# Forgetting-attention pipeline reworked so that one unit handles both heads of a pair, with new step pacing

A Trainium2 kernel in Tile, reviewed for correctness before it was run.

## The reference

~~~python
import jax, jax.numpy as jnp
from jax import lax
import numpy as np
D_MODEL = 2048
BATCH = 1
SEQ = 512
DEPTH = 1
CHUNK = 64
EPS = 1e-6
MIX_WIDTH = D_MODEL
SSD_HEAD_DIM = 64
SSD_INNER = MIX_WIDTH // 2
SSD_HEADS = SSD_INNER // SSD_HEAD_DIM
SSD_GROUPS = 2
SSD_STATE = 128
SSD_CONV = 4
SSD_CONV_DIM = SSD_INNER + 2 * SSD_GROUPS * SSD_STATE
FOX_HEAD_DIM = 64
FOX_INNER = MIX_WIDTH - SSD_INNER
FOX_HEADS = FOX_INNER // FOX_HEAD_DIM
Q_BLOCK = 128
PEER_HEADS = 8
PEER_N_KEYS = 128
PEER_N_EXPERTS = PEER_N_KEYS * PEER_N_KEYS
PEER_KEY_DIM = 256
PEER_TOPK = 16
PEER_TOKEN_BLOCK = 128
IN_SPLITS = (SSD_INNER, SSD_CONV_DIM, SSD_HEADS, FOX_INNER, FOX_INNER, FOX_INNER, FOX_HEADS)
IN_PROJ_DIM = sum(IN_SPLITS)
kernel_name = "hymba_ssd_fox_peer_block"
def rmsnorm(x, w):
    xf = x.astype(jnp.float32)
    xf = xf * lax.rsqrt(jnp.mean(xf * xf, axis=-1, keepdims=True) + EPS)
    return (xf * w.astype(jnp.float32)).astype(x.dtype)
def ssd_chunked(xs, dt, A, Bm, Cm):
    b, l = xs.shape[:2]
    nc = l // CHUNK
    R = SSD_HEADS // SSD_GROUPS
    x = xs.astype(jnp.float32).reshape(b, nc, CHUNK, SSD_GROUPS, R, SSD_HEAD_DIM)
    dtc = dt.reshape(b, nc, CHUNK, SSD_GROUPS, R)
    Bc = Bm.astype(jnp.float32).reshape(b, nc, CHUNK, SSD_GROUPS, SSD_STATE)
    Cc = Cm.astype(jnp.float32).reshape(b, nc, CHUNK, SSD_GROUPS, SSD_STATE)
    a = dtc * A.reshape(SSD_GROUPS, R)
    a_cum = jnp.cumsum(a, axis=2)
    xdt = x * dtc[..., None]
    seg = a_cum[:, :, :, None] - a_cum[:, :, None]
    tri = jnp.tril(jnp.ones((CHUNK, CHUNK), dtype=bool))[None, None, :, :, None, None]
    L = jnp.exp(jnp.where(tri, seg, -jnp.inf))
    cb = jnp.einsum('bctgn,bcsgn->bctsg', Cc, Bc)
    y_diag = jnp.einsum('bctsg,bctsgr,bcsgrp->bctgrp', cb, L, xdt)
    decay_states = jnp.exp(a_cum[:, :, -1:] - a_cum)
    states = jnp.einsum('bcsgn,bcsgr,bcsgrp->bcgrpn', Bc, decay_states, xdt)
    chunk_decay = jnp.exp(a_cum[:, :, -1])
    def step(h, inp):
        s_c, d_c = inp
        return h * d_c[..., None, None] + s_c, h
    h0 = jnp.zeros((b, SSD_GROUPS, R, SSD_HEAD_DIM, SSD_STATE), jnp.float32)
    _, prev = lax.scan(step, h0, (jnp.moveaxis(states, 1, 0), jnp.moveaxis(chunk_decay, 1, 0)))
    prev = jnp.moveaxis(prev, 0, 1)
    y_off = jnp.einsum('bctgn,bcgrpn,bctgr->bctgrp', Cc, prev, jnp.exp(a_cum))
    return (y_diag + y_off).reshape(b, l, SSD_HEADS, SSD_HEAD_DIM)
def ssd_group(z, xbc, dt_raw, conv_w, conv_b, dt_bias, a_log, d_skip, ssd_norm_w):
    b, l = z.shape[:2]
    xbc = lax.conv_general_dilated(
        xbc, conv_w[:, None, :], window_strides=(1,), padding=[(SSD_CONV - 1, 0)],
        dimension_numbers=('NWC', 'WIO', 'NWC'), feature_group_count=SSD_CONV_DIM) + conv_b
    xbc = jax.nn.silu(xbc)
    xs, Bm, Cm = jnp.split(xbc, [SSD_INNER, SSD_INNER + SSD_GROUPS * SSD_STATE], axis=-1)
    xs = xs.reshape(b, l, SSD_HEADS, SSD_HEAD_DIM)
    Bm = Bm.reshape(b, l, SSD_GROUPS, SSD_STATE)
    Cm = Cm.reshape(b, l, SSD_GROUPS, SSD_STATE)
    dt = jax.nn.softplus(dt_raw.astype(jnp.float32) + dt_bias.astype(jnp.float32))
    A = -jnp.exp(a_log.astype(jnp.float32))
    y = ssd_chunked(xs, dt, A, Bm, Cm)
    y = y + d_skip.astype(jnp.float32)[:, None] * xs.astype(jnp.float32)
    y = y.reshape(b, l, SSD_INNER) * jax.nn.silu(z.astype(jnp.float32))
    y = y.reshape(b, l, SSD_GROUPS, SSD_INNER // SSD_GROUPS)
    y = y * lax.rsqrt(jnp.mean(y * y, axis=-1, keepdims=True) + EPS)
    y = y.reshape(b, l, SSD_INNER) * ssd_norm_w.astype(jnp.float32)
    return y.astype(z.dtype)
def fox_group(q, k, v, f_raw, fox_f_bias):
    b, l = q.shape[:2]
    q = q.reshape(b, l, FOX_HEADS, FOX_HEAD_DIM) * (FOX_HEAD_DIM ** -0.5)
    k = k.reshape(b, l, FOX_HEADS, FOX_HEAD_DIM)
    v = v.reshape(b, l, FOX_HEADS, FOX_HEAD_DIM)
    log_f = jax.nn.log_sigmoid(f_raw.astype(jnp.float32) + fox_f_bias.astype(jnp.float32))
    cum = jnp.transpose(jnp.cumsum(log_f, axis=1), (0, 2, 1))
    outs = []
    for i in range(l // Q_BLOCK):
        qs, qe = i * Q_BLOCK, (i + 1) * Q_BLOCK
        s = jnp.einsum('bqhd,bkhd->bhqk', q[:, qs:qe], k[:, :qe]).astype(jnp.float32)
        s = s + cum[:, :, qs:qe, None] - cum[:, :, None, :qe]
        mask = (qs + jnp.arange(Q_BLOCK))[:, None] >= jnp.arange(qe)[None, :]
        p = jax.nn.softmax(jnp.where(mask, s, -jnp.inf), axis=-1)
        outs.append(jnp.einsum('bhqk,bkhd->bqhd', p.astype(v.dtype), v[:, :qe]))
    return jnp.concatenate(outs, axis=1).reshape(b, l, FOX_INNER)
def peer(h, wq, k1, k2, u, v):
    b, l, d = h.shape
    t = h.reshape(-1, d)
    T = t.shape[0]
    q = (t @ wq).reshape(T, PEER_HEADS, 2, PEER_KEY_DIM // 2)
    s1 = jnp.einsum('thd,hnd->thn', q[:, :, 0], k1).astype(jnp.float32)
    s2 = jnp.einsum('thd,hnd->thn', q[:, :, 1], k2).astype(jnp.float32)
    v1, i1 = lax.top_k(s1, PEER_TOPK)
    v2, i2 = lax.top_k(s2, PEER_TOPK)
    cand = (v1[..., :, None] + v2[..., None, :]).reshape(T, PEER_HEADS, PEER_TOPK * PEER_TOPK)
    cand_idx = (i1[..., :, None] * PEER_N_KEYS + i2[..., None, :]).reshape(T, PEER_HEADS, PEER_TOPK * PEER_TOPK)
    sc, pos = lax.top_k(cand, PEER_TOPK)
    idx = jnp.take_along_axis(cand_idx, pos, axis=-1)
    g = jax.nn.softmax(sc, axis=-1).astype(t.dtype)
    def block(args):
        tb, ib, gb = args
        act = jax.nn.gelu(jnp.einsum('thkd,td->thk', u[ib], tb), approximate=False)
        return jnp.einsum('thk,thkd->td', gb * act, v[ib])
    nb = T // PEER_TOKEN_BLOCK
    out = lax.map(block, (t.reshape(nb, PEER_TOKEN_BLOCK, d),
                          idx.reshape(nb, PEER_TOKEN_BLOCK, PEER_HEADS, PEER_TOPK),
                          g.reshape(nb, PEER_TOKEN_BLOCK, PEER_HEADS, PEER_TOPK)))
    return out.reshape(b, l, d)
def setup_inputs(seed: int = 0) -> dict:
    key = jax.random.key(seed)
    ks = jax.random.split(key, 20)
    f32 = jnp.float32
    nrm = lambda k, shape: jax.random.normal(k, shape, f32)
    dt0 = jnp.exp(jax.random.uniform(ks[5], (SSD_HEADS,), f32, np.log(1e-3), np.log(1e-1)))
    return {
        "x": nrm(ks[0], (BATCH, SEQ, D_MODEL)),
        "ln1_w": 1.0 + 0.02 * nrm(ks[1], (D_MODEL,)),
        "w_in": nrm(ks[2], (D_MODEL, IN_PROJ_DIM)) * D_MODEL ** -0.5,
        "conv_w": nrm(ks[3], (SSD_CONV, SSD_CONV_DIM)) * SSD_CONV ** -0.5,
        "conv_b": 0.02 * nrm(ks[4], (SSD_CONV_DIM,)),
        "dt_bias": dt0 + jnp.log(-jnp.expm1(-dt0)),
        "a_log": jnp.log(jax.random.uniform(ks[6], (SSD_HEADS,), f32, 1.0, 16.0)),
        "d_skip": 1.0 + 0.1 * nrm(ks[7], (SSD_HEADS,)),
        "ssd_norm_w": 1.0 + 0.02 * nrm(ks[8], (SSD_INNER,)),
        "fox_f_bias": jnp.linspace(1.0, 6.0, FOX_HEADS, dtype=f32) + 0.1 * nrm(ks[9], (FOX_HEADS,)),
        "w_out": nrm(ks[10], (MIX_WIDTH, D_MODEL)) * MIX_WIDTH ** -0.5,
        "ln2_w": 1.0 + 0.02 * nrm(ks[11], (D_MODEL,)),
        "peer_wq": nrm(ks[12], (D_MODEL, PEER_HEADS * PEER_KEY_DIM)) * D_MODEL ** -0.5,
        "peer_k1": nrm(ks[13], (PEER_HEADS, PEER_N_KEYS, PEER_KEY_DIM // 2)) * (PEER_KEY_DIM // 2) ** -0.5,
        "peer_k2": nrm(ks[14], (PEER_HEADS, PEER_N_KEYS, PEER_KEY_DIM // 2)) * (PEER_KEY_DIM // 2) ** -0.5,
        "peer_u": nrm(ks[15], (PEER_N_EXPERTS, D_MODEL)) * D_MODEL ** -0.5,
        "peer_v": nrm(ks[16], (PEER_N_EXPERTS, D_MODEL)) * PEER_HEADS ** -0.5,
        "lnf_w": 1.0 + 0.02 * nrm(ks[17], (D_MODEL,)),
    }
def reference(x, ln1_w, w_in, conv_w, conv_b, dt_bias, a_log, d_skip, ssd_norm_w,
              fox_f_bias, w_out, ln2_w, peer_wq, peer_k1, peer_k2, peer_u, peer_v, lnf_w):
    split_at = [int(s) for s in np.cumsum(IN_SPLITS)[:-1]]
    for _ in range(DEPTH):
        h = rmsnorm(x, ln1_w)
        proj = h @ w_in
        z, xbc, dt_raw, q, k, v, f_raw = jnp.split(proj, split_at, axis=-1)
        y_ssd = ssd_group(z, xbc, dt_raw, conv_w, conv_b, dt_bias, a_log, d_skip, ssd_norm_w)
        y_fox = fox_group(q, k, v, f_raw, fox_f_bias)
        x = x + jnp.concatenate([y_ssd, y_fox], axis=-1) @ w_out
        x = x + peer(rmsnorm(x, ln2_w), peer_wq, peer_k1, peer_k2, peer_u, peer_v)
    return rmsnorm(x, lnf_w)
_drawn_inputs = setup_inputs
def setup_inputs(seed=0):
    import zlib
    import numpy as np
    out = dict(_drawn_inputs(seed))
    spreads = {}
    factors = {'ssd_norm_w': 8.366, 'lnf_w': 22.492, 'ln2_w': 14.494}
    for name, (base, spread) in spreads.items():
        noise = np.random.default_rng([zlib.crc32(name.encode()), seed]).standard_normal(out[name].shape)
        drawn = base * np.exp(spread * noise) if base else spread * noise
        out[name] = __import__('jax').numpy.asarray(drawn.astype(out[name].dtype))
    for name, factor in factors.items():
        out[name] = (out[name] * factor).astype(out[name].dtype)
    return out
~~~

## The kernel before

This version passed the check below.

Parts that the change does not touch are left out, as marked.

~~~python
from contextlib import ExitStack
import numpy as np
import concourse.bass as bass
import concourse.tile as tile
from concourse import mybir
from concourse.masks import make_identity
F32 = mybir.dt.float32
F32R = mybir.dt.float32r
BF16 = mybir.dt.bfloat16
U32 = mybir.dt.uint32
AF = mybir.ActivationFunctionType
OP = mybir.AluOpType
AX = mybir.AxisListType
PSUM = bass.MemoryType.PSUM
DRAM = bass.MemoryType.DRAM
P = 128
T = 512
NT = 4
D = 2048
KC = 16
EPS = 1e-6
H = 16
HD = 64
PH = 8
TOPK = 16
NE = 16384
DT = 3
DN = DT * P
X = 32
XS = P // X
TD = DN - X
GB = 8
HB = GB // 2
TG = 32
NTG = -(-TD // TG)
NEG = -3.0e38
LATE = 9
G_FIRST = 0.9
G_LAST = 0.9
LAG = 2
SIDE0 = -8.0
SIDE = 0.65
CAND = [16, 8, 5, 4, 3, 2, 2, 2] + [1] * 8
COFF = [int(s) for s in np.cumsum([0] + CAND)]
NCAND = COFF[-1]
B_DTF, B_SSD, B_QK, NWT = 0, 1, 13, 29
def bcast(ap, offset, dims):
    return bass.AP(tensor=ap.tensor, offset=ap.offset + offset, ap=[[0, P]] + dims)
class K:
# ... lines 50 to 52 left out
    def pool(self, es, name, bufs=1, space=None, **kw):
# ... lines 54 to 57 left out
        return es.enter_context(self.tc.tile_pool(name=name, bufs=bufs, **kw))
    def wload(self, src, shape, eng):
        nc = self.nc
        br, bh, bl = self.w_bufs
        raw = self.wp.tile(shape, F32, name="w_raw", tag="w_raw", bufs=br)
        nc.sync.dma_start(raw, src)
        hi = self.wp.tile(shape, F32R, name="w_hi", tag="w_hi", bufs=bh)
        lo = self.wp.tile(shape, F32R, name="w_lo", tag="w_lo", bufs=bl)
# ... lines 66 to 79 left out
    def project_t(self, src, Th, Tl, slot=None, engines=None):
        nc = self.nc
        ps = self.pp.tile([P, T], F32, name="mm", tag="mm", bufs=4)
# ... lines 83 to 89 left out
    def project_n(self, src, Th, Tl, slot=None):
        nc = self.nc
        ps = [self.pp.tile([P, 512], F32, name="mm", tag="mm", bufs=4) for _ in range(NT)]
# ... lines 93 to 101 left out
    def rstd(self, pool, ss, n, w, tag):
        nc = self.nc
        v = pool.tile([P, w], F32, name="rs_v", tag=tag + "v", bufs=2)
        r = pool.tile([P, w], F32, name="rs_r", tag=tag + "r", bufs=2)
        q = pool.tile([P, w], F32, name="rs_q", tag=tag + "q", bufs=2)
# ... lines 107 to 113 left out
    def to_T(self, src, t, Th, Tl, k0=0, n=KC):
        nc = self.nc
        for b in range(0, n, 4):
            tp = self.pp.tile([P, 4, P], F32, name="tp", tag="tp", bufs=2)
# ... lines 118 to 122 left out
    def lnrow(self, w):
        r = self.bp.tile([P, D], F32, name="lnrow", tag="lnrow", bufs=1)
        self.nc.sync.dma_start(r, bcast(w, 0, [[1, D]]))
        return r
    def new_T(self):
        return (self.tpool.tile([P, KC, T], F32R, name="T_hi", tag="T_hi", bufs=1),
                self.tpool.tile([P, KC, T], F32R, name="T_lo", tag="T_lo", bufs=1))
# ... lines 130 to 161 left out
    def consts(self):
        nc, io, cp, fc = self.nc, self.io, self.cp, self.fc
        self.ident = cp.tile([P, P], F32, name="ident")
        make_identity(nc, self.ident)
        self.identb = fc.tile([P, P], BF16, name="identb")
        nc.vector.tensor_copy(self.identb, self.ident)
        self.maskb = fc.tile([P, P], BF16, name="maskb")
# ... lines 169 to 171 left out
        self.maskT = fc.tile([P, P], F32, name="maskT")
# ... lines 173 to 175 left out
        self.iota = cp.tile([P, P], F32, name="iota")
        nc.gpsimd.iota(self.iota, pattern=[[1, P]], base=0, channel_multiplier=0,
                       allow_small_or_imprecise_dtypes=True)
        self.mhalf = cp.tile([P, 4], F32, name="mhalf")
        nc.vector.memset(self.mhalf, -0.5)
        self.convw = fc.tile([P, 12, 4], F32, name="convw")
        nc.scalar.dma_start(self.convw, io["conv_w"])
        self.convb = fc.tile([P, 12], F32, name="convb")
        nc.scalar.dma_start(self.convb, io["conv_b"])
        self.bias = fc.tile([64, 1], F32, name="bias")
# ... lines 186 to 188 left out
        self.sgn = fc.tile([64, 1], F32, name="sgn")
        nc.vector.memset(self.sgn[0:32, :], 1.0)
        nc.vector.memset(self.sgn[32:64, :], -1.0)
        self.alog = fc.tile([16, 1], F32, name="alog")
        nc.scalar.dma_start(self.alog, io["a_log"])
        self.dskip = fc.tile([P, H], F32, name="dskip")
        nc.scalar.dma_start(self.dskip, bcast(io["d_skip"], 0, [[1, H]]))
    def front(self, es_fox):
        tc, nc, io = self.tc, self.nc, self.io
        Th, Tl = self.new_T()
        self.mixn = self.bp.tile([P, NT, 1024], F32, name="mixn", tag="mixn")
        self.mixf = self.bp.tile([P, 8, T], F32, name="mixf", tag="mixf")
        with ExitStack() as es:
            xp = self.pool(es, "xp")
            for t in range(NT):
                xt = xp.tile([P, D], F32, name="xt", tag="xt", bufs=4)
                jk = xp.tile([P, 512], BF16, name="jk", tag="jk", bufs=2)
                ss = xp.tile([P, 5], F32, name="ss", tag="ss", bufs=2)
                for c in range(4):
                    cs = slice(c * 512, (c + 1) * 512)
                    nc.sync.dma_start(xt[:, cs], io["x"][t][:, cs])
                    nc.scalar.activation(jk, xt[:, cs], AF.Square, accum_out=ss[:, c:c + 1])
                if t == 0:
                    ln1 = self.lnrow(io["ln1_w"])
                else:
                    for c in range(4):
                        cs = slice(c * 512, (c + 1) * 512)
                        nc.gpsimd.tensor_mul(xt[:, cs], xt[:, cs], ln1[:, cs])
                nc.vector.reduce_sum(ss[:, 4:5], ss[:, 0:4], axis=AX.X)
                r = self.rstd(xp, ss[:, 4:5], D, 1, "n1")
                for c in range(4):
                    cs = slice(c * 512, (c + 1) * 512)
                    if t == 0:
                        nc.vector.scalar_tensor_tensor(xt[:, cs], xt[:, cs], r, ln1[:, cs], op0=OP.mult, op1=OP.mult)
                    else:
                        nc.vector.tensor_scalar(xt[:, cs], xt[:, cs], r, None, op0=OP.mult)
                    self.to_T(xt[:, cs], t, Th, Tl, 4 * c, 4)
        with ExitStack() as es:
# ... lines 227 to 232 left out
        self.fox_v(Th, Tl)
        fp = self.pool(es_fox, "fox")
        self.fox_steps = self.fox(fp)
        qk = self.fox_qk(0, Th, Tl, fp, None)
        for hp in range(8):
            self.fox_in = (hp,) + qk
            if hp < 7:
                qk = self.fox_qk(hp + 1, Th, Tl, fp, lambda: next(self.fox_steps, None))
        self.dump("mixn", self.mixn)
        self.dump("mixf", self.mixf)
    def dtf(self, Th, Tl, xp):
        nc, io, cp = self.nc, self.io, self.cp
        ps = self.project_t(io["wT"][B_DTF], Th, Tl, engines=(nc.gpsimd,))
        N = 64
        new = lambda n: xp.tile([N, T], F32, name=n, tag=n)
        v, e, s, s2, p = new("dv"), new("de"), new("dsx"), new("ds2"), new("dp")
        nc.vector.tensor_scalar(v, ps[:N, :], self.bias, self.sgn, op0=OP.add, op1=OP.mult)
        nc.vector.scalar_tensor_tensor(e, v, -1.0, v, op0=OP.mult, op1=OP.max)
        nc.scalar.activation(e, e, AF.Exp, scale=-1.0)
        nc.vector.tensor_scalar(s, e, 2.0, None, op0=OP.add)
        nc.vector.reciprocal(s, s)
        nc.vector.tensor_mul(s, s, e)
        nc.vector.tensor_mul(s2, s, s)
        nc.vector.tensor_scalar(p, s2, 1.0 / 19, None, op0=OP.mult)
        for c in (17, 15, 13, 11, 9, 7, 5, 3):
            nc.vector.scalar_tensor_tensor(p, p, 1.0 / c, s2, op0=OP.add, op1=OP.mult)
        nc.vector.scalar_tensor_tensor(p, p, 1.0, s, op0=OP.add, op1=OP.mult)
        nc.vector.tensor_scalar(p, p, 2.0, None, op0=OP.mult)
        sp = xp.tile([N, T], F32, name="softp")
        nc.vector.scalar_tensor_tensor(sp, v, 0.0, p, op0=OP.max, op1=OP.add)
        ab = xp.tile([N, T], F32, name="ab")
        nc.vector.memset(ab, 0.0)
        A = xp.tile([16, 1], F32, name="Aneg")
        nc.scalar.activation(A, self.alog, AF.Exp)
        nc.vector.tensor_scalar(e[0:16, :], sp[0:16, :], A, -1.0, op0=OP.mult, op1=OP.mult)
        ones = xp.tile([N, T], F32, name="ones", tag="ones")
        nc.vector.memset(ones, 1.0)
        for c in range(NT):
            s_ = slice(c * P, (c + 1) * P)
            nc.vector.tensor_tensor_scan(ab[0:16, s_], ones[0:16, s_], e[0:16, s_], 0.0,
                                         op0=OP.mult, op1=OP.add)
        nc.vector.tensor_tensor_scan(ab[32:48, :], ones[32:48, :], sp[32:48, :], 0.0,
                                     op0=OP.mult, op1=OP.subtract)
        self.rows = self.dp.tile([N, T], F32, name="rows")
        nc.scalar.dma_start(self.rows, ab)
        self.nab = self.fc.tile([P, NT, N], F32, name="nab")
        self.nsp = self.fc.tile([P, NT, N], F32, name="nsp")
        for src, dst in ((ab, self.nab), (sp, self.nsp)):
            tp = self.pp.tile([P, NT, N], F32, name="tp", tag="tp", bufs=2)
            for c in range(NT):
                nc.tensor.transpose(tp[:, c, :], src[:, c * P:(c + 1) * P], self.ident[:N, :N])
            nc.vector.tensor_copy(dst, tp)
        self.eac = self.fc.tile([P, NT, H], F32, name="eac")
        nc.scalar.activation(self.eac, self.nab[:, :, 0:16], AF.Exp)
        self.dump("ab", ab)
        self.dump("sp", sp)
    def conv(self, blk, ps, pool, tag):
        nc = self.nc
        acc = pool.tile([P, T], F32, name="cv_" + tag, tag="cv_" + tag, bufs=2 if tag == "x" else 1)
        w = lambda k: self.convw[:, blk, k:k + 1]
        nc.vector.tensor_scalar(acc, ps, w(3), self.convb[:, blk:blk + 1], op0=OP.mult, op1=OP.add)
        for k in range(3):
            n = 3 - k
            nc.vector.scalar_tensor_tensor(acc[:, n:], ps[:, :T - n], w(k), acc[:, n:],
                                           op0=OP.mult, op1=OP.add)
        nc.scalar.activation(acc, acc, AF.Silu)
        return acc
    def ssd(self, g, Th, Tl, sp):
# ... lines 301 to 303 left out
        R = 8
        CT = self.conv(10 + g, self.project_t(wT[b0 + 1], Th, Tl), sp, "C")
        BT = self.conv(8 + g, self.project_t(wT[b0], Th, Tl), sp, "B")
        Bn = sp.tile([P, NT, P], F32, name="Bn", tag="Bn")
        tp = self.pp.tile([P, NT, P], F32, name="tp", tag="tp", bufs=2)
        for c in range(NT):
            nc.tensor.transpose(tp[:, c, :], BT[:, c * P:(c + 1) * P], self.ident)
        nc.scalar.activation(Bn, tp, AF.Copy)
        xs = sp.tile([P, NT, 512], F32, name="xs", tag="xs")
        for j in range(4):
            xT = self.conv(4 * g + j, self.project_t(wT[b0 + 2 + j], Th, Tl), sp, "x")
            tp = self.pp.tile([P, NT, P], F32, name="tp", tag="tp", bufs=2)
            for c in range(NT):
                nc.tensor.transpose(tp[:, c, :], xT[:, c * P:(c + 1) * P], self.ident)
            nc.scalar.activation(xs[:, :, j * P:(j + 1) * P], tp, AF.Copy)
        zps = self.project_n(io["wN"][g], Th, Tl)
        mix = self.mixn[:, :, g * 512:(g + 1) * 512]
        for t in range(NT):
            nc.scalar.activation(mix[:, t, :], zps[t], AF.Silu)
        nw = sp.tile([P, 512], F32, name="nw", tag="nw")
        nc.sync.dma_start(nw, bcast(io["ssd_norm_w"], g * 512, [[1, 512]]))
        ss = sp.tile([P, NT], F32, name="sss", tag="sss")
        hb = lambda ap: ap[:, :, None].to_broadcast([P, R, HD])
        hv = lambda ap: ap.rearrange("p (r d) -> p r d", r=R)
        prev = None
        for c in range(NT):
            arow = sp.tile([P, R, P], F32, name="arow", tag="arow", bufs=1)
            nc.sync.dma_start(arow, bcast(self.rows, g * R * T + c * P, [[T, R], [1, P]]))
            an = self.nab[:, c, g * R:(g + 1) * R]
            dtn = self.nsp[:, c, g * R:(g + 1) * R]
            cd = sp.tile([P, R], F32, name="cd", tag="cd", bufs=2)
            dc = sp.tile([P, R], F32, name="dc", tag="dc", bufs=2)
            nc.vector.tensor_sub(dc, arow[:, :, P - 1], an)
            nc.scalar.activation(dc, dc, AF.Exp)
            nc.scalar.activation(cd, arow[:, :, P - 1], AF.Exp)
            nc.vector.tensor_sub(arow, arow, an[:, :, None].to_broadcast([P, R, P]))
            nc.vector.tensor_scalar(arow, arow, 0.0, None, op0=OP.min)
            nc.scalar.activation(arow, arow, AF.Exp)
            cb = self.pp.tile([P, P], F32, name="at", tag="at", bufs=2)
            cs = slice(c * P, (c + 1) * P)
            nc.tensor.matmul(cb, BT[:, cs], CT[:, cs], start=True, stop=True)
            cbm = sp.tile([P, P], F32, name="cbm", tag="cbm", bufs=2)
            nc.vector.tensor_mul(cbm, cb, self.maskT)
            M = sp.tile([P, R, P], F32, name="M", tag="M", bufs=1)
            nc.vector.tensor_mul(M, arow, cbm[:, None, :].to_broadcast([P, R, P]))
            xdt = sp.tile([P, 512], F32, name="xdt", tag="xdt", bufs=1)
            nc.vector.tensor_mul(hv(xdt), hv(xs[:, c, :]), hb(dtn))
            yd = self.pp.tile([P, 512], F32, name="at", tag="at", bufs=2)
            for r in range(R):
                nc.tensor.matmul(yd[:, r * HD:(r + 1) * HD], M[:, r, :], xdt[:, r * HD:(r + 1) * HD],
                                 start=True, stop=True)
            y = sp.tile([P, 512], F32, name="y", tag="y", bufs=2)
            nc.vector.tensor_mul(hv(y), hv(xs[:, c, :]), hb(self.dskip[:, g * R:(g + 1) * R]))
            nc.vector.tensor_add(y, y, yd)
            if c:
                yo = self.pp.tile([P, 512], F32, name="at", tag="at", bufs=2)
                nc.tensor.matmul(yo, CT[:, cs], prev, start=True, stop=True)
                tmp = sp.tile([P, 512], F32, name="yt", tag="yt", bufs=1)
                nc.vector.tensor_mul(hv(tmp), hv(yo), hb(self.eac[:, c, g * R:(g + 1) * R]))
                nc.vector.tensor_add(y, y, tmp)
            if c < NT - 1:
                nc.vector.tensor_mul(hv(xdt), hv(xdt), hb(dc))
                st = self.pp.tile([P, 512], F32, name="at", tag="at", bufs=2)
                nc.tensor.matmul(st, Bn[:, c, :], xdt, start=True, stop=True)
                new = sp.tile([P, 512], F32, name="prev", tag="prev", bufs=2)
                if c:
                    nc.vector.tensor_mul(hv(new), hv(prev), hb(cd))
                    nc.vector.tensor_add(new, new, st)
                else:
                    nc.vector.tensor_copy(new, st)
                prev = new
            nc.vector.tensor_mul(mix[:, c, :], mix[:, c, :], y)
            nc.scalar.activation(y, mix[:, c, :], AF.Square, accum_out=ss[:, c:c + 1])
        r = self.rstd(sp, ss, 512, NT, "sn")
        for c in range(NT):
            nc.vector.scalar_tensor_tensor(mix[:, c, :], mix[:, c, :], r[:, c:c + 1], nw,
                                           op0=OP.mult, op1=OP.mult)
    def fox_v(self, Th, Tl):
        nc = self.nc
        self.vn = self.bp.tile([P, NT, 1024], F32, name="vn", tag="vn")
        for i in range(2):
            ps = self.project_n(self.io["wN"][2 + i], Th, Tl)
            for t in range(NT):
                nc.scalar.activation(self.vn[:, t, i * 512:(i + 1) * 512], ps[t], AF.Copy)
    def fox_qk(self, hp, Th, Tl, fp, slot):
        nc, io = self.nc, self.io
        q = fp.tile([P, T], F32, name="fq", tag="fq", bufs=2)
        k = fp.tile([P, T], F32, name="fk", tag="fk", bufs=2)
        nc.scalar.activation(q, self.project_t(io["wT"][B_QK + 2 * hp], Th, Tl, slot), AF.Copy, scale=HD ** -0.5)
        nc.scalar.activation(k, self.project_t(io["wT"][B_QK + 2 * hp + 1], Th, Tl, slot), AF.Copy)
        return q, k
    def fox(self, fp):
        nc = self.nc
        waiting = []
        def unit(hp, q, k, hh, t, crow):
            h = 2 * hp + hh
            rs = slice(hh * HD, (hh + 1) * HD)
            qe = (t + 1) * P
            ts_ = slice(t * P, qe)
            S = self.pp.tile([P, T], F32, name="at", tag="at", bufs=2)
            nc.tensor.matmul(S[:, :qe], q[rs, ts_], k[rs, :qe], start=True, stop=False, skip_group_check=True)
            nc.tensor.matmul(S[:, ts_], self.identb, self.maskb, start=False, stop=True, skip_group_check=True)
            pr = fp.tile([P, T], F32, name="pr", tag="pr", bufs=4)
            nc.vector.scalar_tensor_tensor(pr[:, :qe], S[:, :qe], self.nab[:, t, 32 + h:33 + h],
                                           crow[:, :qe], op0=OP.add, op1=OP.subtract)
            mx = fp.tile([P, 1], F32, name="mx", tag="mx", bufs=4)
            nc.vector.tensor_reduce(mx, pr[:, :qe], axis=AX.X, op=OP.max, negate=True)
            sm = fp.tile([P, 1], F32, name="sm", tag="sm", bufs=4)
            nc.scalar.activation(pr[:, :qe], pr[:, :qe], AF.Exp, bias=mx, accum_out=sm)
            nc.vector.reciprocal(sm, sm)
            nc.vector.tensor_scalar(pr[:, :qe], pr[:, :qe], sm, None, op0=OP.mult)
            yield
            yield
            tp = self.pp.tile([P, NT, P], F32, name="tp", tag="tp", bufs=2)
            for c in range(t + 1):
                nc.tensor.transpose(tp[:, c, :], pr[:, c * P:(c + 1) * P], self.ident)
            pT = fp.tile([P, NT, P], F32, name="pT", tag="pT", bufs=3)
            nc.scalar.activation(pT[:, :t + 1, :], tp[:, :t + 1, :], AF.Copy)
            yield
            yT = self.pp.tile([P, P], F32, name="tp", tag="tp", bufs=2)
            for c in range(t + 1):
                nc.tensor.matmul(yT[rs, :], self.vn[:, c, h * HD:(h + 1) * HD], pT[:, c, :],
                                 start=(c == 0), stop=(c == t), skip_group_check=True)
            nc.vector.tensor_copy(self.mixf[rs, hp, ts_], yT[rs, :])
        def advance():
            for u in waiting[:]:
                if next(u, 0) == 0:
                    waiting.remove(u)
        while True:
            hp, q, k = self.fox_in
            for hh in range(2):
                crow = fp.tile([P, T], F32, name="crow", tag="crow", bufs=2)
                nc.sync.dma_start(crow, bcast(self.rows, (32 + 2 * hp + hh) * T, [[1, T]]))
                for t in range(NT):
                    advance()
                    waiting.append(unit(hp, q, k, hh, t, crow))
                    next(waiting[-1])
                    yield
            if hp == 7:
                break
        while waiting:
            advance()
            yield
    def mid_first(self, es):
        nc, io = self.nc, self.io
        self.mixT = Th, Tl = self.new_T()
        def split(slot, c):
            nc.scalar.activation(Th[:, slot, :], self.mixf[:, c, :], AF.Copy)
            nc.vector.tensor_sub(Tl[:, slot, :], self.mixf[:, c, :], Th[:, slot, :].bitcast(F32))
        for c in range(6):
            split(c, c)
        def slot(kc):
            if kc < 4:
                for t in (2 * (kc % 2), 2 * (kc % 2) + 1):
                    self.to_T(self.mixn[:, t, (kc // 2) * 512:(kc // 2 + 1) * 512], t, Th, Tl, 7 + 4 * (kc // 2), 4)
            if kc == 4:
                split(6, 6)
            if next(self.fox_steps, 0) == 0 and not done:
                done.append(1)
                split(15, 7)
        done = []
        self.hp = self.pool(es, "h2p", side="right")
        self.xin = self.hp.tile([P, NT, 512], F32, name="xin", tag="h2n", bufs=1)
        for t in range(NT):
            nc.sync.dma_start(self.xin[:, t, :], io["x"][t][:, 0:512])
        return self.project_n(io["wo"][0], Th, Tl, slot)
    def mid(self, es, es_t2, first):
        nc, io = self.nc, self.io
        self.t2 = self.pool(es_t2, "t2", side="right")
        mp = self.mp = self.pool(es, "mid", side="right")
        ln2 = mp.tile([P, D], F32, name="ln2")
        nc.sync.dma_start(ln2, bcast(io["ln2_w"], 0, [[1, D]]))
        self.x1d = [self.dp.tile([P, D], F32, name=f"x1d{t}") for t in range(NT)]
        self.x1 = x1 = [mp.tile([P, D], F32, name=f"x1_{t}") for t in range(NT)]
        self.ss2 = ss = mp.tile([P, NT, 4], F32, name="ss2")
        for dc in range(4):
            cs = slice(dc * 512, (dc + 1) * 512)
            if dc == 3:
                self.xin = self.hp.tile([P, NT, 512], F32, name="xin", tag="h2n", bufs=1)
            xr = [self.xin[:, t, :] if dc in (0, 3) else x1[t][:, cs] for t in range(NT)]
            if dc:
                for t in range(NT):
                    nc.sync.dma_start(xr[t], io["x"][t][:, cs])
            ps = self.project_n(io["wo"][dc], *self.mixT) if dc else first
            for t in range(NT):
                nc.vector.tensor_add(xr[t], xr[t], ps[t])
                nc.scalar.dma_start(self.x1d[t][:, cs], xr[t])
                jk = mp.tile([P, 512], BF16, name="jk2", tag="jk2", bufs=2)
                nc.scalar.activation(jk, xr[t], AF.Square, accum_out=ss[:, t, dc:dc + 1])
            for t in range(NT):
                eng = nc.gpsimd if dc < 3 else nc.vector
                eng.tensor_mul(x1[t][:, cs], xr[t], ln2[:, cs])
    def mid_norm(self):
        nc, mp, x1 = self.nc, self.mp, self.x1
        self.T2 = [self.t2.tile([P, KC, DN], F32R, name=f"T2{n}", tag=f"T2{n}", bufs=1) for n in "hl"]
        self.T3 = [self.sx.tile([P, KC, P], F32R, name=f"T3{n}", tag="S", bufs=4) for n in "hl"]
        sm = mp.tile([P, NT], F32, name="sm2")
        nc.vector.reduce_sum(sm, self.ss2, axis=AX.X)
        r = self.rstd(mp, sm, D, NT, "n2")
        self.h2n = self.hp.tile([P, D], F32, name="h2n", tag="h2n", bufs=1)
        for t in range(NT):
            o = self.h2n if t == DT else x1[t]
            for c in range(4):
                cs = slice(c * 512, (c + 1) * 512)
                if c < 2:
                    nc.scalar.activation(o[:, cs], x1[t][:, cs], AF.Copy, scale=r[:, t:t + 1])
                else:
                    nc.vector.tensor_scalar(o[:, cs], x1[t][:, cs], r[:, t:t + 1], None, op0=OP.mult)
                if t < DT:
                    self.to_T(o[:, cs], t, *self.T2, 4 * c, 4)
                else:
                    self.to_T(o[:, cs], 0, *self.T3, 4 * c, 4)
            if t == DT - 1:
                self.hxd = self.dp.tile([X, D], F32, name="hxd")
                nc.sync.dma_start(self.hxd, o[P - X:, :])
    def scores(self, tk):
        nc, io = self.nc, self.io
        kT = self.sx.tile([P, 16, P], F32, name="kT", tag="S", bufs=4)
        nc.sync.dma_start(kT, io["kT"])
        v = [tk.tile([P, PH, 2, TOPK], F32, name=f"tk_v{t}") for t in range(NT)]
        iu = [tk.tile([P, PH, 2, TOPK], U32, name=f"tk_iu{t}") for t in range(NT)]
        post = None
        for c4 in range(4):
            qp = [self.pp.tile([P, DN], F32, name="mm", tag="mm", bufs=4) for _ in range(4)]
            q3 = self.pp.tile([P, 512], F32, name="at", tag="at", bufs=2)
            for kc, wh, wl in self.wpieces(io["wq"][c4], KC, (2, 512), (nc.vector, nc.gpsimd)):
                f, l = kc == 0, kc == KC - 1
                for j in range(4):
                    c = slice(j * P, (j + 1) * P)
                    nc.tensor.matmul(qp[j], wh[:, c], self.T2[0][:, kc, :], start=f, stop=False)
                    nc.tensor.matmul(qp[j], wh[:, c], self.T2[1][:, kc, :], start=False, stop=False)
                    nc.tensor.matmul(qp[j], wl[:, c], self.T2[0][:, kc, :], start=False, stop=l)
                nc.tensor.matmul(q3, self.T3[0][:, kc, :], wh, start=f, stop=False)
                nc.tensor.matmul(q3, self.T3[0][:, kc, :], wl, start=False, stop=False)
                nc.tensor.matmul(q3, self.T3[1][:, kc, :], wh, start=False, stop=l)
                if kc == 1 and post:
                    post()
            q = [tk.tile([P, T], F32, name="pq", tag="tk_q", bufs=4) for _ in range(4)]
            for j in range(4):
                nc.scalar.activation(q[j][:, :DN], qp[j], AF.Copy)
            qn = tk.tile([P, 512], F32, name="qn", tag="tk_oh", bufs=3)
            nc.scalar.activation(qn, q3, AF.Copy)
            def post(c4=c4, q=q, qn=qn):
                tp = self.pp.tile([P, 4, P], F32, name="tp", tag="tp", bufs=2)
                for j in range(4):
                    nc.tensor.transpose(tp[:, j, :], qn[:, j * P:(j + 1) * P], self.ident)
                for j in range(4):
                    hh = c4 * 4 + j
                    nc.scalar.activation(q[j][:, DN:], tp[:, j, :], AF.Copy)
                    sp = self.pp.tile([P, NT, P], F32, name="tp", tag="tp", bufs=2)
                    for t in range(NT):
                        nc.tensor.matmul(sp[:, t, :], q[j][:, t * P:(t + 1) * P], kT[:, hh, :], start=True, stop=True)
                    S = tk.tile([P, NT, P], F32, name="S", tag="tk_oh", bufs=3)
                    nc.scalar.activation(S, sp, AF.Copy)
                    for t in (3, 0, 1, 2):
                        self.top16(tk, S[:, t, :], v[t][:, hh // 2, hh % 2, :], iu[t][:, hh // 2, hh % 2, :], "mr1")
        post()
        return v, iu
    def top16(self, pool, S, v, i, tag):
        nc = self.nc
        w = S.shape[-1]
        s2 = pool.tile([P, w], F32, name="mr", tag=tag, bufs=2)
        nc.vector.max(out=v[:, 0:8], in_=S)
        nc.vector.max_index(out=i[:, 0:8], in_max=v[:, 0:8], in_values=S)
        nc.vector.match_replace(out=s2, in_to_replace=v[:, 0:8], in_values=S, imm_value=NEG)
        nc.vector.max(out=v[:, 8:16], in_=s2)
        nc.vector.max_index(out=i[:, 8:16], in_max=v[:, 8:16], in_values=s2)
    def topk(self, t, up, v, iu, res):
        nc = self.nc
        new = lambda n, shape, dt=F32, b=1: up.tile(shape, dt, name=n, tag=n, bufs=b)
        ix = new("tk_ix", [P, PH, 2, TOPK])
        nc.vector.tensor_copy(ix, iu)
        nc.vector.tensor_scalar(ix[:, :, 0, :], ix[:, :, 0, :], 128.0, None, op0=OP.mult)
        cand = new("tk_cand", [P, PH, NCAND])
        code = new("tk_code", [P, PH, NCAND])
        for src, dst in ((v, cand), (ix, code)):
            for i in range(9):
                n = CAND[i] if i < 8 else 8
                o = dst[:, :, COFF[i]:COFF[i] + n]
                if i < 8:
                    nc.vector.tensor_add(o, src[:, :, 1, :n], src[:, :, 0, i:i + 1].to_broadcast([P, PH, n]))
                else:
                    nc.vector.tensor_add(o, src[:, :, 0, 8:16], src[:, :, 1, 0:1].to_broadcast([P, PH, n]))
            yield 2.5
        sc = new("tk_sc", [P, PH, TOPK])
        pu = new("tk_pu", [P, PH, TOPK], U32)
        pf = new("tk_pf", [P, PH, TOPK])
        ex = new("tk_ex", [P, PH, TOPK])
        for h in range(PH):
            self.top16(up, cand[:, h, :], sc[:, h, :], pu[:, h, :], "mr2")
            yield 0.7
        nc.vector.tensor_copy(pf, pu)
        for h in range(PH):
            for k in (slice(0, 8), slice(8, 16)):
                oh = up.tile([P, 8, NCAND], F32, name="tk_sel", tag="tk_q", bufs=4)
                nc.vector.tensor_tensor(oh, self.iota[:, None, :NCAND].to_broadcast([P, 8, NCAND]),
                                        pf[:, h, k, None].to_broadcast([P, 8, NCAND]), op=OP.is_equal)
                nc.gpsimd.tensor_mul(oh, oh, code[:, h, None, :].to_broadcast([P, 8, NCAND]))
                op = nc.vector.tensor_reduce(ex[:, h, k], oh, axis=AX.X, op=OP.add)
            self.pace_v = op.ins
            yield 1.5
        g = new("tk_g", [P, PH, TOPK], F32, 2)
        nc.vector.tensor_sub(g, sc, sc[:, :, 0:1].to_broadcast([P, PH, TOPK]))
        nc.scalar.activation(g, g, AF.Exp)
        sm = new("tk_sm", [P, PH])
        nc.vector.reduce_sum(sm, g, axis=AX.X)
        nc.vector.reciprocal(sm, sm)
        nc.vector.tensor_mul(g, g, sm[:, :, None].to_broadcast([P, PH, TOPK]))
        eu = new("tk_eu", [P, PH * TOPK], U32, 2)
        nc.vector.tensor_copy(eu, ex.rearrange("p h k -> p (h k)"))
        res["g"], res["eu"] = g.rearrange("p h k -> p (h k)"), eu
        self.dump(f"ex{t}", ex)
        self.dump(f"g{t}", g)
        yield 1.0
    def gates(self, t, up, res):
        nc = self.nc
        new = lambda n, shape, dt=F32, b=1: up.tile(shape, dt, name=n, tag=n, bufs=b)
# ... lines 621 to 626 left out
        def turn():
            tp = self.pp.tile([P, 3, P], F32, name="tp", tag="tp", bufs=2)
            for j, src in enumerate((fi[:, 0, :], fi[:, 1, :], res["g"])):
                nc.tensor.transpose(tp[:, j, :], src, self.ident)
            nc.scalar.activation(tr, tp, AF.Copy)
        yield 1.0, turn
        yield None, None
        for p in range(-(-min(P, TD - t * P) // TG)):
            gb = [up.tile([P, 64, TG], F32, name="gb", tag="gb", bufs=2) for _ in range(2)]
            for k4 in range(0, TG, 4):
                B = up.tile([P, 4, P], F32, name="ga_B", tag="tk_q", bufs=4)
# ... lines 638 to 640 left out
                A = up.tile([P, 4, P], F32, name="ga_A", tag="tk_oh", bufs=3)
                op = nc.vector.tensor_tensor(A, self.iota[:, None, :].to_broadcast([P, 4, P]),
                                             tr[:, 0, c:c + 4, None].to_broadcast([P, 4, P]), op=OP.is_equal)
                for k in range(4):
                    nc.scalar.activation(A[:, k, :], A[:, k, :], AF.Copy, scale=tr[:, 2, c + k:c + k + 1])
                self.pace_v = op.ins
                def mm(A=A, B=B, k4=k4, gb=gb, p=p):
                    tag = "at" if k4 % 8 else "tp"
                    ps = self.pp.tile([P, 4, P], F32, name=tag, tag=tag, bufs=2)
                    for k in range(4):
                        nc.tensor.matmul(ps[:, k, :], B[:, k, :], A[:, k, :], start=True, stop=True)
                    for i in range(2):
                        nc.scalar.activation(gb[i][:, :, k4:k4 + 4],
                                             ps[:, :, i * 64:(i + 1) * 64].rearrange("p k n -> p n k"), AF.Copy)
                    if k4 + 4 == TG:
                        for i in range(2):
                            nc.scalar.dma_start(self.Gd[:, t * (P // TG) + p, i * 64:(i + 1) * 64, :], gb[i])
                yield 1.0, mm
    def gather(self):
        nc, io = self.nc, self.io
        for n, h, idx, g in ((P, self.h2n, self.idx3, self.g3), (X, None, self.idxx, self.gx)):
            if h is None:
                h = self.sx.tile([P, D], F32, name="hx", tag="S", bufs=4)
                for i in range(XS):
                    nc.gpsimd.dma_start(h[i * X:(i + 1) * X, :], self.hxd)
            act = self.cp.tile([P, n], F32, name="act", tag=f"act{n}")
            def rows(src, j):
                row = self.sx.tile([P, D], F32, name="row", tag="S", bufs=4)
# ... lines 669 to 674 left out
            def add(row, j):
                if j == 0 and n == P:
                    self.x2g = self.hp.tile([P, D], F32, name="x2g", tag="h2n", bufs=1)
                    nc.gpsimd.dma_start(self.x2g, self.x1d[DT])
                elif j == 0:
                    self.accx = self.sx.tile([P, D], F32, name="accx", tag="S", bufs=4)
# ... lines 681 to 696 left out
    def peer_init(self):
        self.NG = P // GB
        self.turn_ = 0
        self.Gd = self.dp.tile([P, NTG, P, TG], F32, name="Gd")
        self.idxx = self.cp.tile([P, X], U32, name="idxx")
        self.gx = self.cp.tile([P, X], F32, name="gx")
        self.Ad = {}
        self.idx3 = self.cp.tile([P, P], U32, name="idx3")
        self.g3 = self.cp.tile([P, P], F32, name="g3")
# ... lines 706 to 718 left out
    def bank(self):
        self.turn_ = (self.turn_ + 1) % 4
        tag = ("mm", "at", "mm", "tp")[self.turn_]
        return self.pp.tile([P, TD], F32, name=tag, tag=tag, bufs=4 if tag == "mm" else 2)
    def up(self, side=None):
        nc = self.nc
        Th, Tl = self.T2
        A = self.sx.tile([P, HB, TD], F32, name="A", tag="A", bufs=2)
        for i in range(HB):
            ps = self.bank() if side is None else self.pp.tile([P, TD], F32, name="mm", tag="mm", bufs=4)
# ... lines 729 to 746 left out
    def peer_prologue(self, tk, top):
# ... lines 748 to 791 left out
        with self.tc.manual_schedule(engines={nc.tensor.engine}):
            while state["on"] or hi % 2:
                A = self.up(side)
                self.Ad[hi] = self.dp.tile([P, HB, TD], F32, name=f"Ad{hi}")
# ... lines 796 to 798 left out
    def gate(self, hi, A, fu):
        nc = self.nc
        G = fu.tile([P, NTG, HB, TG], F32, name="G", tag="G", bufs=1)
# ... lines 802 to 807 left out
    def split(self, As, fu):
        nc, W = self.nc, []
        for q in range(GB // 2):
            A = As[q // 2][:, 2 * (q % 2):2 * (q % 2) + 2, :]
            Wh = fu.tile([P, 2, TD], F32R, name="Wh", tag="Wh", bufs=4)
            Wl = fu.tile([P, 2, TD], F32R, name="Wl", tag="Wl", bufs=4)
# ... lines 814 to 845 left out
    def peer(self, es, first):
        nc, io = self.nc, self.io
        fu = self.pool(es, "fu")
        self.x2T = fu.tile([P, KC, TD], F32, name="x2T")
        self.fresh = True
        pick = fu.tile([P, P], F32, name="pick")
# ... lines 852 to 856 left out
        for gi in list(range(first, self.NG)) + list(range(first)):
            As = []
            for hi in (2 * gi, 2 * gi + 1):
                if gi >= first:
                    A = self.up()
                else:
                    A = self.sx.tile([P, HB, TD], F32, name="A", tag="A", bufs=2)
# ... lines 864 to 869 left out
            if gi == self.NG - 1:
                x1 = self.t2.tile([P, DT, D], F32, name="x1e", tag="T2h", bufs=1)
# ... lines 872 to 875 left out
        lnf = self.sx.tile([P, D], F32, name="lnf", tag="S", bufs=4)
        nc.sync.dma_start(lnf, bcast(io["lnf_w"], 0, [[1, D]]))
        ss = fu.tile([P, NT, 4], F32, name="ss3")
# ... lines 879 to 882 left out
        def after(dc):
            cs = slice(dc * 512, (dc + 1) * 512)
            for t in range(DT):
                n = min(P, TD - t * P)
                tp = self.pp.tile([P, 512], F32, name="tp", tag="tp", bufs=2)
# ... lines 888 to 901 left out
    def square(self, fu, x2, t, dc, ss):
        jk = fu.tile([P, 512], BF16, name="jk3", tag="G", bufs=1)
        self.nc.scalar.activation(jk, x2[t][:, dc * 512:(dc + 1) * 512], AF.Square, accum_out=ss[:, t, dc:dc + 1])
    def finish(self, fu, x2, tiles, ss, lnf):
        nc, n = self.nc, len(tiles)
        sm = fu.tile([P, n], F32, name="sm3", tag=f"sm3{n}")
# ... lines 908 to 950 left out
def kernel(**inputs):
# ... lines 952 to 955 left out
    for name, a in layout(inputs).items():
        arrays[f"in_{name}_dram"] = a
        io[name] = nc.dram_tensor(f"in_{name}_dram", a.shape, mybir.dt.from_np(a.dtype),
                                  kind="ExternalInput").ap()
    out = nc.dram_tensor("out_0_dram", (NT, P, D), F32, kind="ExternalOutput").ap()
# ... lines 961 to 965 left out
~~~

## The change

The attention generator used to run one unit per head and query block. Now one unit covers both heads of a pair, so their 64-row score matmuls are issued back to back on the two halves of the array. The two PV products interleave in one PSUM tile, and a single 128-partition copy evacuates them. Each head pair still takes eight steps, so the projections that drive the generator keep their rhythm, and the tail is drained at two steps per slot to finish the last mix slice earlier.

~~~diff
--- before.py
+++ after.py
@@ -394,52 +394,67 @@
         return q, k
     def fox(self, fp):
         nc = self.nc
         waiting = []
-        def unit(hp, q, k, hh, t, crow):
-            h = 2 * hp + hh
-            rs = slice(hh * HD, (hh + 1) * HD)
+        def unit(hp, q, k, t, crow):
             qe = (t + 1) * P
             ts_ = slice(t * P, qe)
-            S = self.pp.tile([P, T], F32, name="at", tag="at", bufs=2)
-            nc.tensor.matmul(S[:, :qe], q[rs, ts_], k[rs, :qe], start=True, stop=False, skip_group_check=True)
-            nc.tensor.matmul(S[:, ts_], self.identb, self.maskb, start=False, stop=True, skip_group_check=True)
-            pr = fp.tile([P, T], F32, name="pr", tag="pr", bufs=4)
-            nc.vector.scalar_tensor_tensor(pr[:, :qe], S[:, :qe], self.nab[:, t, 32 + h:33 + h],
-                                           crow[:, :qe], op0=OP.add, op1=OP.subtract)
-            mx = fp.tile([P, 1], F32, name="mx", tag="mx", bufs=4)
-            nc.vector.tensor_reduce(mx, pr[:, :qe], axis=AX.X, op=OP.max, negate=True)
-            sm = fp.tile([P, 1], F32, name="sm", tag="sm", bufs=4)
-            nc.scalar.activation(pr[:, :qe], pr[:, :qe], AF.Exp, bias=mx, accum_out=sm)
-            nc.vector.reciprocal(sm, sm)
-            nc.vector.tensor_scalar(pr[:, :qe], pr[:, :qe], sm, None, op0=OP.mult)
+            rs = [slice(hh * HD, (hh + 1) * HD) for hh in range(2)]
+            S = [self.pp.tile([P, T], F32, name="at", tag="at", bufs=2) for _ in range(2)]
+            for hh in range(2):
+                nc.tensor.matmul(S[hh][:, :qe], q[rs[hh], ts_], k[rs[hh], :qe], start=True, stop=False,
+                                 skip_group_check=True)
+            prs = []
+            for hh in range(2):
+                h = 2 * hp + hh
+                nc.tensor.matmul(S[hh][:, ts_], self.identb, self.maskb, start=False, stop=True,
+                                 skip_group_check=True)
+                pr = fp.tile([P, T], F32, name="pr", tag="pr", bufs=4)
+                nc.vector.scalar_tensor_tensor(pr[:, :qe], S[hh][:, :qe], self.nab[:, t, 32 + h:33 + h],
+                                               crow[hh][:, :qe], op0=OP.add, op1=OP.subtract)
+                mx = fp.tile([P, 1], F32, name="mx", tag="mx", bufs=4)
+                nc.vector.tensor_reduce(mx, pr[:, :qe], axis=AX.X, op=OP.max, negate=True)
+                sm = fp.tile([P, 1], F32, name="sm", tag="sm", bufs=4)
+                nc.scalar.activation(pr[:, :qe], pr[:, :qe], AF.Exp, bias=mx, accum_out=sm)
+                prs.append((pr, sm))
+            for pr, sm in prs:
+                nc.vector.reciprocal(sm, sm)
+                nc.vector.tensor_scalar(pr[:, :qe], pr[:, :qe], sm, None, op0=OP.mult)
             yield
             yield
-            tp = self.pp.tile([P, NT, P], F32, name="tp", tag="tp", bufs=2)
-            for c in range(t + 1):
-                nc.tensor.transpose(tp[:, c, :], pr[:, c * P:(c + 1) * P], self.ident)
-            pT = fp.tile([P, NT, P], F32, name="pT", tag="pT", bufs=3)
-            nc.scalar.activation(pT[:, :t + 1, :], tp[:, :t + 1, :], AF.Copy)
+            yield
+            pT = []
+            for pr, sm in prs:
+                tp = self.pp.tile([P, NT, P], F32, name="tp", tag="tp", bufs=2)
+                for c in range(t + 1):
+                    nc.tensor.transpose(tp[:, c, :], pr[:, c * P:(c + 1) * P], self.ident)
+                pT.append(fp.tile([P, NT, P], F32, name="pT", tag="pT", bufs=3))
+                nc.scalar.activation(pT[-1][:, :t + 1, :], tp[:, :t + 1, :], AF.Copy)
             yield
             yT = self.pp.tile([P, P], F32, name="tp", tag="tp", bufs=2)
             for c in range(t + 1):
-                nc.tensor.matmul(yT[rs, :], self.vn[:, c, h * HD:(h + 1) * HD], pT[:, c, :],
-                                 start=(c == 0), stop=(c == t), skip_group_check=True)
-            nc.vector.tensor_copy(self.mixf[rs, hp, ts_], yT[rs, :])
+                for hh in range(2):
+                    h = 2 * hp + hh
+                    nc.tensor.matmul(yT[rs[hh], :], self.vn[:, c, h * HD:(h + 1) * HD], pT[hh][:, c, :],
+                                     start=(c == 0), stop=(c == t), skip_group_check=True)
+            nc.vector.tensor_copy(self.mixf[:, hp, ts_], yT)
         def advance():
             for u in waiting[:]:
                 if next(u, 0) == 0:
                     waiting.remove(u)
         while True:
             hp, q, k = self.fox_in
+            crow = []
             for hh in range(2):
-                crow = fp.tile([P, T], F32, name="crow", tag="crow", bufs=2)
-                nc.sync.dma_start(crow, bcast(self.rows, (32 + 2 * hp + hh) * T, [[1, T]]))
-                for t in range(NT):
-                    advance()
-                    waiting.append(unit(hp, q, k, hh, t, crow))
-                    next(waiting[-1])
-                    yield
+                crow.append(fp.tile([P, T], F32, name="crow", tag="crow", bufs=3))
+                nc.sync.dma_start(crow[hh], bcast(self.rows, (32 + 2 * hp + hh) * T, [[1, T]]))
+            for t in range(NT):
+                advance()
+                waiting.append(unit(hp, q, k, t, crow))
+                next(waiting[-1])
+                yield
+                advance()
+                yield
             if hp == 7:
                 break
         while waiting:
             advance()
@@ -457,11 +472,12 @@
                 for t in (2 * (kc % 2), 2 * (kc % 2) + 1):
                     self.to_T(self.mixn[:, t, (kc // 2) * 512:(kc // 2 + 1) * 512], t, Th, Tl, 7 + 4 * (kc // 2), 4)
             if kc == 4:
                 split(6, 6)
-            if next(self.fox_steps, 0) == 0 and not done:
-                done.append(1)
-                split(15, 7)
+            for _ in range(1 if kc < 8 else 2):
+                if next(self.fox_steps, 0) == 0 and not done:
+                    done.append(1)
+                    split(15, 7)
         done = []
         self.hp = self.pool(es, "h2p", side="right")
         self.xin = self.hp.tile([P, NT, 512], F32, name="xin", tag="h2n", bufs=1)
         for t in range(NT):
~~~

## The check

The check is the build for the chip, then a run in the instruction-level simulator with its race detector on. The run must end, and the outputs must be finite and agree with the reference within bounds. The ways it can end:

A. it passes
B. a data race: two accesses to the same memory (SBUF, PSUM or DRAM) that nothing orders, a PSUM bank conflict among them
C. a semaphore race: a wait that different increments can meet, or an increment or clear that is not ordered with a wait and can change what the wait sees
D. deadlock or hang: instructions wait on each other for ever, whether the build finds the cycle, the simulator stops, or the run times out
E. NaN or inf turns up in an output or on the way
F. wrong values: finite, but they differ from the reference by more than the check allows
G. a read of memory that was never written or still holds another tile's data, or an access out of bounds
H. the build refuses the kernel: no space, an operand or instruction that the hardware rules do not allow, or a check of the builder such as low-precision accumulation
I. the chip stops the program with an error

## The review, before the run

**Step count.** The old body yielded 2 × 4 times per head pair. The new body yields twice for each of four `t`, which is also eight. `hp, q, k = self.fox_in` is therefore read on the same call as before. `if hp == 7: break` and the drain loop are unchanged.

**Unit timeline.** A unit born at tick 2i runs its scores there. It only yields at 2i+1 and 2i+2, transposes at 2i+3, and does PV and the copy at 2i+4.
- The last unit of a pair is born at tick 6 and finishes at tick 10, which is tick 2 of the next pair.
- Pair 5 finishes during pair 6, before the initial `split(c, c)` for c < 6.
- Pair 6 finishes at kc = 2, before `split(6, 6)` at kc = 4.
- Pair 7 takes ticks 0–7 on kc 0–7. Ticks 8 and 9 fall on kc 8, and tick 10 on kc 9.
- The second call at kc 9 gets the sentinel, and `split(15, 7)` runs well before slot 15 is consumed. `done` still prevents a second split.

**SBUF slots.**
- `pr`, bufs=4: two per unit, held from 2i to 2i+3. Units i and i+1 hold four. Unit i+2 starts at 2i+4, after unit i's transposes in code order.
- `sm` and `mx`, bufs=4: used only inside the first stage.
- `pT`, bufs=3: two are written at 2i+3 and read at 2i+4. The next pair is written at 2i+5.
- `crow`, bufs=3: two per pair, read last at tick 6. The next pair's second `crow` reuses the slot of this pair's first, whose readers are all earlier in code order.
- `crow` is a fresh list for each pair, so a waiting unit cannot see it rebound.

For each tag, the tile that must be released has all its accessors earlier in code order, so no slot cycle forms.

**PSUM "at".** Two `S` tiles take two slots, each a full 2 KiB bank. Both QK groups are open at once, but in different banks. The Trainium skill's PSUM page (PSUM — Partial Sum Buffer) says that a start clears bits only in the bank and quadrants written, so the mask matmul with `start=False` still accumulates. The row tiles at partitions 0 and 64 write different banks. Each S is read by the vector engine after its own mask matmul.

**PSUM "tp" and the interleaved PV groups.** This place deserves the least trust. `yT[rs[0], :]` and `yT[rs[1], :]` share a bank with both groups open, and the second `start=(c == 0)` arrives between the first group's c = 0 and c = 1 matmuls. The outputs cover partitions 0–63 and 64–127, which are quadrants 0–1 and 2–3. By the same page, groups in different quadrants are independent, and different column tiles may write one bank together. No partial sum is lost. `skip_group_check=True` is on both. All 128 × 128 elements are written before `nc.vector.tensor_copy(self.mixf[:, hp, ts_], yT)`. Tags rotate tpA, tpB, yT, and each is evacuated before its slot is needed again.

**Indices.** `h = 2 * hp + hh` selects `nab`, the `vn` columns and the `rows` offset exactly as before. Partition halves of `mixf` match `rs[hh]`. Only `pT[hh][:, c, :]` with c ≤ t is read, and that part was written.

**Numerics.** The operations and operands of each head are unchanged, and the reciprocal and scale are only moved later. The PEER top-k sees the same scores.

**Space.** One extra `crow` buffer costs 2 KiB per partition. The fox pool comes to about 29 KiB, plus 8 KiB for `xin`. The visible tiles of the earlier SSD pool, alongside the same long-lived buffers, come to about 41 KiB. The weight pool is not shown, so some risk stays.

**Races.** All ordering comes from Tile's tracking. No manual semaphore or manual schedule is involved in this region.

Chances: A 89%, B 1%, C 1%, D 2%, E 1%, F 3%, G 1%, H 2%, I 0%.

Forecast: A

## The result

The version passed the check. It also gave the right result on a Trainium2 chip.

## Which parts matter

Each of these was run through the same check:

- the change without its part at lines 425 to 427 (from `nc.tensor.matmul(yT[rs, :], self.vn[:, c, h * HD:(h + 1) * HD], pT[:, `) of the kernel before: was refused by the build ("ValueError: Slice must be None, int, slice, DynSlice, or RuntimeValue /   line 240, in <lambda>: qk = self.fox_qk(hp + 1, Th, Tl, fp, lambda: next(self.fox_steps, None)) /   line 449, in fox: advance()")

## Why

The check passed and a Trainium2 chip gave the right result. The accounts below of why each place holds are read from the code. No slip named below was run, apart from the left-out part.

**Two open groups in one bank.** Both heads now accumulate in one `yT` tile, with `start=(c == 0)` on each. For t ≥ 1, head 1's start falls between head 0's c = 0 and c = 1 matmuls. The outputs are `yT[rs[0], :]`, partitions 0–63, and `yT[rs[1], :]`, partitions 64–127. The Trainium skill's page "PSUM — Partial Sum Buffer" says a start clears written-bits over the bank only in the 32-partition quadrants written, so head 0's bits survive. Had the two heads shared partitions in different columns of that bank, head 1's start would have cleared head 0's bits. Head 0's c = 1 product would then have replaced its c = 0 product, giving finite wrong values with no error.

**Two score groups open together.** `S[0]` and `S[1]` are `[P, T]` F32 tiles of 2 KiB, one bank each. Both QK starts therefore precede both mask matmuls (`start=False`) without touching each other's bits. The row tiles at partitions 0 and 64 also write different banks. Packing both heads into one bank would have lost both protections.

**The merged copy.** `nc.vector.tensor_copy(self.mixf[:, hp, ts_], yT)` reads all 128 partitions. It stands after the loop over `c` and `hh`, which writes both halves. Tile's tracking orders the copy after those matmuls.

**Order between the generator and its readers.** A unit born at tick 2i transposes at 2i+3 and copies at 2i+4. The last unit of a pair is born at tick 6 and copies at tick 10, which is tick 2 of the next pair. If the loop in `project_n` calls `slot` once per `kc`, pair 6's last copy is traced at kc 2. `split(6, 6)` is traced at kc 4, ahead of that slot's own step. One more idle `yield` would still keep this order. Two more would put the copy after the split in code order. If the kernel still built, the split would then read 128 columns of `mixf` never written, which the simulator fills with NaN. For pair 7, the generator is exhausted on the second call at kc 9, and only then does `split(15, 7)` run.

**Slots.**
- `pr`: four slots hold two units. The tile first written at tick 2i+4 follows the transposes that free its slot, which are traced one tick earlier, at 2i+3.
- `crow`: with three slots, a pair's second row waits for the previous pair's first row, whose last reader stands earlier in code. With `bufs=1`, `crow[1]`'s DMA would wait for `crow[0]`. The later units that still read `crow[0]` need `pr` slots that come after tiles computed from `crow[1]`. That is a cycle.
- `pT`: three slots suffice, since a unit's pair is read one tick after it is written and the next pair follows one tick later.

**Numerics.** Each head keeps its operands and its order of `c`. The reciprocal and the scale now come after both exponentials, with the same operands.

**What the left-out run decides.** Restoring the old PV lines was refused with "Slice must be None, int, slice, DynSlice, or RuntimeValue". In the new version `rs` is a list, and the old line indexes with it directly. This shows that the PV lines and the new `rs` belong together. It says nothing about the interleaved accumulation, and no run isolates that, the pacing or the buffer counts.

## On a chip

By the skill page on PSUM, a bank collision mostly appears on hardware as a status error with bad data, and lost written-bits appear only as wrong numbers, so real concurrency of the 64-row and 64-column tiles was a point to confirm on a chip. The chip run gave the right result for this kernel, which is evidence on that point, though no trace shows how far the tiles overlapped. The placement in separate banks and separate quadrants rests on the code; the page is the reason to expect it to be safe.

## The review in hindsight

The forecast was right. The deciding step was on the interleaved PV groups: "The outputs cover partitions 0–63 and 64–127, which are quadrants 0–1 and 2–3." It tied the two starts to the region each one clears, instead of relying on `skip_group_check=True`, which by its name skips a check.

The second useful step was the tick table. It placed the last copy of pair 6 at kc 2 and the split at kc 4, and so closed the unwritten-read risk that the longer unit could have opened.

One real limit is that the kc figures assume one `slot` call per `kc`, and the review does not mark that as an assumption. The space estimate was flagged as uncertain, and the accepted build settles it.

## What to carry to other kernels

When two accumulation groups are interleaved in one PSUM tile, write down the bank and the 32-partition quadrants of each output. Separate quadrants keep a second start from clearing the first group's bits, while separate columns of the same quadrants do not. When a software pipeline gains a stage or merges units, recount the tick of each unit's last write and compare it in code order with the first reader outside the generator. When a name changes type, as a slice becoming a list does, check every line that indexes with it; the run with the old lines was refused at build.
